# A change to a kernel

A Trainium2 kernel in Tile for eight cores. Each change is traced through the code before it is run; then its result is given, and at the end why.

## The inputs

From the reference program:

~~~python
D_MODEL = 1024
BATCH = 1
SEQ = 512
DEPTH = 2
N_MIXERS = 2
N_HGRN_LAYERS = (DEPTH + 1) // 2
N_ATTN_LAYERS = DEPTH // 2
HGRN_EXPAND = 128
HGRN_HEADS = D_MODEL // HGRN_EXPAND
HGRN_HEAD_K = HGRN_EXPAND
HGRN_HEAD_V = D_MODEL // HGRN_HEADS
HGRN_CHUNK = 32
ATTN_HEAD_DIM = 64
ATTN_HEADS = D_MODEL // (2 * ATTN_HEAD_DIM)
ATTN_BLOCK = 128
ROPE_THETA = 10000.0
MOE_GROUPS = 4
MOE_EXPERTS_PER_GROUP = 8
MOE_EXPERTS = MOE_GROUPS * MOE_EXPERTS_PER_GROUP
MOE_TOP_K = 2
MOE_FF = D_MODEL // 2
MOE_BLOCK = 256
DEEPNORM_ALPHA = (2 * DEPTH) ** 0.25
DEEPNORM_BETA = (8 * DEPTH) ** -0.25
NORM_EPS = 1e-5
kernel_name = "hybrid_hgrn2_diffattn_hmoe_deepnorm"
_drawn_inputs = setup_float32
def setup_float32(seed: int = 0) -> dict:
    key = jax.random.key(0)
    ks = jax.random.split(key, 24)
    D, F, E = D_MODEL, MOE_FF, MOE_EXPERTS
    nrm = lambda k, shape, s: jax.random.normal(k, shape, jnp.float32) * s
    hgrn_w_in = nrm(ks[6], (N_HGRN_LAYERS, D, 4 * D), D ** -0.5)
    hgrn_w_in = hgrn_w_in.at[:, :, 2 * D:3 * D].multiply(DEEPNORM_BETA)
    attn_w_in = nrm(ks[10], (N_ATTN_LAYERS, D, 3 * D), D ** -0.5)
    attn_w_in = attn_w_in.at[:, :, 2 * D:].multiply(DEEPNORM_BETA)
    return {
        "x": nrm(ks[0], (BATCH, SEQ, D), 1.0),
        "c": nrm(ks[1], (BATCH, D), 1.0),
        "ada_w": nrm(ks[2], (DEPTH, D, 6 * D), 0.5 * D ** -0.5),
        "ada_b": nrm(ks[3], (DEPTH, 6 * D), 0.02),
        "ln_g": 1.0 + nrm(ks[4], (DEPTH, 2, D), 0.02),
        "ln_b": nrm(ks[5], (DEPTH, 2, D), 0.02),
        "hgrn_w_in": hgrn_w_in,
        "hgrn_w_out": nrm(ks[7], (N_HGRN_LAYERS, D, D), DEEPNORM_BETA * D ** -0.5),
        "hgrn_lb": nrm(ks[8], (N_HGRN_LAYERS, HGRN_HEADS * HGRN_HEAD_K), 0.5),
        "hgrn_norm_w": 1.0 + nrm(ks[9], (N_HGRN_LAYERS, HGRN_HEAD_V), 0.02),
        "attn_w_in": attn_w_in,
        "attn_w_out": nrm(ks[11], (N_ATTN_LAYERS, D, D), DEEPNORM_BETA * D ** -0.5),
        "attn_lambda": nrm(ks[12], (N_ATTN_LAYERS, 4, ATTN_HEAD_DIM), 0.1),
        "attn_subln_w": 1.0 + nrm(ks[13], (N_ATTN_LAYERS, 2 * ATTN_HEAD_DIM), 0.02),
        "router_g_w": nrm(ks[14], (DEPTH, D, MOE_GROUPS), D ** -0.5),
        "router_g_b": nrm(ks[15], (DEPTH, MOE_GROUPS), 0.01),
        "router_e_w": nrm(ks[16], (DEPTH, D, E), D ** -0.5),
        "router_e_b": nrm(ks[17], (DEPTH, E), 0.01),
        "moe_w1": nrm(ks[18], (DEPTH, E, D, F), D ** -0.5),
        "moe_w3": nrm(ks[19], (DEPTH, E, D, F), D ** -0.5),
        "moe_w2": nrm(ks[20], (DEPTH, E, F, D), DEEPNORM_BETA * F ** -0.5),
    }
def setup_float32(seed=0):
    import zlib
    import numpy as np
    out = dict(_drawn_inputs(seed))
    spreads = {}
    factors = {'ada_b': 4.767,
     'hgrn_norm_w': 146.846,
     'attn_lambda': 8.0,
     'attn_subln_w': 110.116,
     'router_g_b': 198.155,
     'router_e_b': 168.593}
    for name, (base, spread) in spreads.items():
        noise = np.random.default_rng([zlib.crc32(name.encode()), seed]).standard_normal(out[name].shape)
        drawn = base * np.exp(spread * noise) if base else spread * noise
        out[name] = __import__('jax').numpy.asarray(drawn.astype(out[name].dtype))
    for name, factor in factors.items():
        out[name] = (out[name] * factor).astype(out[name].dtype)
    return out
def setup_inputs():
    return {k: jnp.asarray(v).astype(jnp.bfloat16) for k, v in setup_float32(0).items()}
~~~

## The kernel

This version passes the check below. Parts that the changes do not touch are left out, as marked.

~~~python
import math
import numpy as np
import ml_dtypes
from concourse import mybir
import concourse.bass as bass
from concourse.dve_ops import TENSOR_MUL_SAT
from concourse.kernels.custom_comms.mesh import tile_mesh_allgather_device, tile_mesh_alltoall_device
AF = mybir.ActivationFunctionType
ALU = mybir.AluOpType
AX = mybir.AxisListType
# ... lines 11 to 16 stand in the diff
BIG = 3.0e38
LINIT = 0.8 - 0.6 * math.exp(-0.3)
LEVELS = (1, 2, 4, 8, 16, 32, 64)
LNEXP = "natural_log_exp_and_others"
def input_shard_spec():
    A = ("core_a", "core_b", "hbm")
    F4 = ("core_a", "core_b")
    return {"c": (None, A), "ada_w": (None, A, None),
            "moe_w1": (None, None, None, F4), "moe_w3": (None, None, None, F4),
            "moe_w2": (None, None, F4, None)}
def _consts():
    parts, off = [], {}
    pos = 0
    def add(name, a):
        nonlocal pos
        a = np.asarray(a, np.float32)
        off[name] = (pos, a.shape[1])
        pos += a.shape[1]
        parts.append(a)
    add("ident", np.eye(128))
    add("ones", np.ones((128, 128)))
# ... lines 38 to 44 left out
    add("tri", t[:, None] < t[None, :])
# ... lines 46 to 56 left out
    return np.concatenate(parts, 1).astype(ml_dtypes.bfloat16), off
# ... lines 58 to 61 left out
def _body(tc, ins, outs):
    nc = tc.nc
    V, S_, T, GP = nc.vector, nc.scalar, nc.tensor, nc.gpsimd
    cnp, coff = _consts()
    NC0 = 256
    cdram = nc.inline_tensor(cnp, name="consts")
    p_ = np.arange(128)[:, None]
    slot_np = (64 * (p_ // 16) + p_ % 16 + 16 * np.arange(4)[None, :] + 1).astype(np.float32)
    sdram = nc.inline_tensor(slot_np, name="slots")
    with tc.sbuf_pool(name="sb", bufs=1) as sb, tc.sbuf_pool(name="ex", bufs=4) as ex:
        pid = nc.partition_id()
        consts = sb.tile([128, cnp.shape[1]], BF, name="consts_sb")
        def C(name):
            o, n = coff[name]
            return consts[:, o:o + n]
        ident = C("ident")
# ... lines 78 to 84 stand in the diff
        vA = sb.tile([128, 66], F32, name="vA")
        vK = sb.tile([128, 2, 4, 8], F32, name="vK")
        wrb = [sb.tile([128, 8, 40], BF, name="wrb%d" % i) for i in range(2)]
        rb = [sb.tile([64, 40], BF, name="rb%d" % i) for i in range(2)]
        lp = sb.tile([128, 256], BF, name="lp")
        for i in range(2):
            GP.memset(wrb[i][:, :, 4:8], 0.0)
            GP.memset(rb[i][:, 4:8], -3.0e38)
        slotid = sb.tile([128, 4], F32, name="slotid")
        xoA = sb.tile([128, 8, 64], F32, name="xoA", tag="xoA", bufs=2)
        awin = sb.tile([128, 8, 3, 128], BF, name="awin")
        og = sb.tile([128, 512], BF, name="og", tag="og")
        PT = sb.tile([128, 4, 512], BF, name="PT", tag="PT")
        vKb = sb.tile([128, 2, 4, 8], BF, name="vKb")
# ... lines 99 to 107 left out
        def bc(v, n=64):
            return v.unsqueeze(2).to_broadcast([128, 8, n])
        ewt = {}
        eslice = bass.ds
# ... lines 112 to 116 left out
        stage = sb.tile([128, 512, 8], BF, name="stage")
# ... lines 118 to 127 left out
        def load_up(i, g):
            h4 = (pid & 1) * 4
            w1 = ex.tile([128, 4, 8, 128], BF, name="w1")
            w3 = ex.tile([128, 4, 8, 128], BF, name="w3")
            w2 = ex.tile([128, 4, 1024], BF, name="w2")
            ewt[i, g] = (w1, w3, w2)
            for a in range(0, 4, 2):
                e = bass.ds(h4 + (g * 8 + a), 2)
                pdma(w1[:, a:a + 2, :, :].rearrange("p e k f -> p e (k f)"), ins["moe_w1"][i, e, :, :].rearrange("e (p k) f -> p e (k f)", p=128), w1[0:1, a, 0, 0:1])
                pdma(w3[:, a:a + 2, :, :].rearrange("p e k f -> p e (k f)"), ins["moe_w3"][i, e, :, :].rearrange("e (p k) f -> p e (k f)", p=128), w3[0:1, a, 0, 0:1])
        def load_down(i, g):
            h4 = (pid & 1) * 4
            w2 = ewt[i, g][2]
            for a in range(0, 4, 2):
                e = bass.ds(h4 + (g * 8 + a), 2)
                pdma(w2[:, a:a + 2, :], ins["moe_w2"][i, e, :, :].rearrange("e f d -> f e d"), w2[0:1, a, 0:1])
        def warm(ps, n, tag="warm"):
            wp = ps.tile([128, 256], F32, name="warm", tag=tag)
            for _ in range(n):
                T.matmul(wp[:], ident, consts[:, 0:256], start=True, stop=True)
        with tc.sbuf_pool(name="hpo", bufs=1) as ho:
# ... lines 149 to 152 left out
            with tc.sbuf_pool(name="ip", bufs=1) as ip:
# ... lines 154 to 175 left out
                def modpart(mps, lhs, out):
# ... lines 177 to 181 left out
                    S_.copy(hi[:, :n], p[:, :n, 0])
# ... lines 183 to 185 left out
                def alt(i, a, off):
                    v = aw[i, a][:, off:off + 1024].rearrange("r (p k) -> r k p", k=8)
# ... lines 188 to 190 left out
                tile_mesh_allgather_device(tc, mAall[:], mA[:], "R p f -> S p R f", replica_groups=G)
                GP.memset(stage[:], 0.0)
                for s in (1, 0, 2, 3):
                    if s == 1:
                        gate(mA[0:1, 0:1])
                    nc.sync.dma_start(out=win[:, :, s, :], in_=ins["hgrn_w_in"][0, :, bass.ds(pid * 128 + s * 1024, 128)].rearrange("(k p) f -> p k f", p=128))
# ... lines 197 to 218 left out
                for q in range(4):
                    for h in range(2):
                        p = ps.tile([128, 4, 128], BF, name="xtp", tag="xtp", bufs=2)
                        for a in range(4):
                            dt = h * 4 + a
                            T.transpose(p[:, a, :], x_sb[:, q, dt * 128:(dt + 1) * 128], ident)
                        if h:
                            V.tensor_copy(xT[:, 4:8, q * 128:(q + 1) * 128], p[:])
                        else:
                            S_.copy(xT[:, 0:4, q * 128:(q + 1) * 128], p[:])
                vB = sb.tile([128, 96], F32, name="vB")
                pv2 = ps.tile([128, 96], BF, name="pv2", tag="pv")
                T.transpose(pv2[:], vecB[:], ident[0:96, 0:96])
                V.tensor_copy(vB[:], pv2[:])
                V.tensor_reduce(mod[:, 0:16], mAall[:].rearrange("p r f -> p f r"), axis=AX.X, op=ALU.add)
                V.tensor_tensor(mod[:, 0:16], mod[:, 0:16], vB[:, 0:16], op=ALU.add)
                V.tensor_scalar(mod[:, 8:16], mod[:, 8:16], 1.0, None, op0=ALU.add)
                for dt in range(8):
                    if dt % 3 == 2:
                        S_.activation(hT[:, dt, :], xT[:, dt, :], AF.Identity, bias=mod[:, dt:dt + 1], scale=mod[:, 8 + dt:9 + dt])
# ... lines 239 to 250 left out
                S_.activation(KK[:], zp[:], AF.Sigmoid, scale=-1.0)
                V.tensor_scalar(xoA[:], xT[:, :, bass.ds(pid * 64, 64)], ALPHA, None, op0=ALU.mult)
                qp = proj(0)
                qb = ho.tile([128, 512], BF, name="qb", tag="qb")
                S_.copy(qb[:], qp[:])
# ... lines 256 to 262 left out
                S_.copy(vb[:], vp[:])
# ... lines 264 to 266 left out
                    sl = slice(q * 128, (q + 1) * 128)
                    T.matmul(pd[:, q, :], KK[:, sl], qb[:, sl], start=True, stop=True)
                ad = ho.tile([128, 4, 128], BF, name="ad", tag="ad")
                V.tensor_tensor(ad[:], pd[:], ident.unsqueeze(1).to_broadcast([128, 4, 128]), op=ALU.mult)
                pv = ps.tile([128, 66], BF, name="pv", tag="pv")
                T.transpose(pv[:], vecA[:], ident[0:66, 0:66])
                S_.copy(vA[:], pv[:])
                gp_ = proj(3)
                gs = ho.tile([128, 512], F32, name="gs", tag="gs")
                S_.activation(gs[:], gp_[:], AF.Sigmoid)
                S_.preload_act_table_set(LNEXP)
                gw = ho.tile([128, 512], F32, name="gw", tag="gw")
                V.scalar_tensor_tensor(gw[:], gp_[:], vA[:, 64:65], gs[:], op0=ALU.mult, op1=ALU.mult)
                mB0 = ho.tile([128, 48], F32, name="mB0")
# ... lines 281 to 287 stand in the diff
                    else:
                        V.tensor_reduce(mBs[:, 48:112], mB1all[:].rearrange("p r f -> p f r"), axis=AX.X, op=ALU.add)
                def finish_mod_p(i):
                    for dst, so, n in (((16, 0, 16), (32, 24, 16)), ((48, 48, 16), (64, 64, 16), (80, 88, 16)))[i]:
                        GP.tensor_tensor(mod[:, dst:dst + n], mBs[:, so:so + n], vB[:, dst:dst + n], op=ALU.add)
                    for o in ((32,), (56, 80))[i]:
                        GP.tensor_scalar(mod[:, o:o + 8], mod[:, o:o + 8], 1.0, None, op0=ALU.add)
                    GP.tensor_copy(vK[:, i], vKb[:, i])
                    for c, so in (((0, 16), (1, 40)), ((0, 80), (1, 104)))[i]:
                        GP.tensor_tensor(modK[:, i, c, :], mBs[:, so:so + 8], vK[:, i, c, :], op=ALU.add)
                    GP.tensor_scalar(modK[:, i, 1, :], modK[:, i, 1, :], 1.0, None, op0=ALU.add)
            Ks, Wp, cs, bb = [], [], [], []
            def combine(a, b, sc, sh, nm):
                A = sb.tile([128, 8], F32, name=nm + "A")
                B = sb.tile([128, 8], F32, name=nm + "B")
                GP.tensor_tensor(A[:], a, sc, op=ALU.mult)
                GP.tensor_tensor(B[:], b, sc, op=ALU.mult)
                GP.tensor_tensor(B[:], B[:], sh, op=ALU.add)
                return A, B
            def combineA(a, b, nm):
                A = sb.tile([128, 8], F32, name=nm + "A")
                B = sb.tile([128, 8], F32, name=nm + "B")
                GP.tensor_scalar(A[:], a, ALPHA, None, op0=ALU.mult)
                GP.tensor_scalar(B[:], b, ALPHA, None, op0=ALU.mult)
                return A, B
            wfs, prs, Bs = {}, {}, {}
            def router_prep_p(i):
                KA, KB = combine(vK[:, i, 2, :], vK[:, i, 3, :], modK[:, i, 1, :], modK[:, i, 0, :], "k%d" % i)
                A, B = combine(LNG(i, 0), LNB(i, 0), M(i, 4), M(i, 3), "s%d" % i)
                Ks.append((KA, KB))
                wf = sb.tile([128, 8, 40], F32, name="wf", tag="wf")
                GP.tensor_copy(wf[:], wrb[i][:])
                W = sb.tile([128, 8, 40], F32, name="Wp%d" % i)
                GP.tensor_tensor(W[:], wf[:], A[:].unsqueeze(2).to_broadcast([128, 8, 40]), op=ALU.mult)
                Wp.append(W)
                wfs[i], Bs[i] = wf, B
            def router_prep_t(ps, i):
# ... lines 325 to 327 left out
                for k in range(8):
                    T.matmul(pr_[:, 1, :], B[:, k:k + 1].to_broadcast([128, 64]), wf[:, k, :], start=(k == 0), stop=(k == 7))
# ... lines 330 to 339 left out
            if True:
# ... lines 341 to 346 left out
                load_up(0, 0)
                nc.sync.dma_start(out=lp[:], in_=ins["attn_lambda"][0:1, :, :].rearrange("o a b -> o (a b)").partition_broadcast(128))
                if True:
                    for q in range(4):
                        T.matmul(oT[:, q * 128:(q + 1) * 128], vb[:, q, :], ad[:, q, :], start=(q == 0), stop=False, skip_group_check=True)
                    for h in LEVELS:
                        if h == 4:
                            modpart(ps, std(0, 1) + alt(0, 1, 1024), mB0[:, 0:24])
                        if h == 8:
                            modpart(ps, std(0, 2) + alt(0, 2, 0), mB0[:, 24:48])
                            b0 = tc.collective(replica_groups=G, shared_outs=[mB0all[:]], sems=1)
                            c0 = b0.__enter__()
                            bcast_ag(c0, 0, mB0all[:], mB0[:], "R p f -> S p R f")
# ... lines 360 to 367 left out
                        V.tensor_tensor(al[:], pl[:], C("m%d" % h).unsqueeze(1).to_broadcast([128, 4, 64]), op=ALU.mult)
                        for q in range(4):
                            T.matmul(OV[:, q, :, 1, :], vb[:, q, :], al[:, q, :], start=False, stop=False, skip_group_check=True)
# ... lines 371 to 374 left out
                        V.tensor_tensor(Q2, Q2, FV[:, :, 0].unsqueeze(2).to_broadcast([128, nb, h]), op=ALU.mult)
                        GP.tensor_tensor(K2, K2, FV[:, :, 1].unsqueeze(2).to_broadcast([128, nb, h]), op=ALU.mult)
# ... lines 377 to 383 left out
                    S_.copy(a1[:], p1[:])
                    for a, (i, j) in enumerate(((1, 0), (3, 2))):
                        T.matmul(oT[:, i * 128:(i + 1) * 128], vb[:, j, :], a1[:, a, :], start=False, stop=False, skip_group_check=True)
# ... lines 387 to 392 left out
                    S_.copy(a2[:], p2[:])
                    for j in range(2):
                        T.matmul(oT[:, 256:512], vb[:, j, :], a2[:, j, :], start=False, stop=(j == 1), skip_group_check=True)
# ... lines 396 to 403 left out
                    for hh in range(2):
# ... lines 405 to 407 left out
                        T.matmul(ss[:], ones, sq[:, hs], start=True, stop=True)
                        sss.append(ss)
                    router_prep_t(ps, 0)
                    for hh in range(2):
                        hs = slice(hh * 256, hh * 256 + 256)
                        S_.activation(rs[:, hs], sss[hh][:], AF.Ln, bias=epsT[:], scale=1.0 / 128)
                        S_.activation(rs[:, hs], rs[:, hs], AF.Exp, scale=-0.5)
# ... lines 415 to 422 left out
                def outproj(i, og, wo, xoA, r, nwarm):
                    oall = sb.tile([128, 8, 64], BF, name="oall", tag="oall")
                    so = [oall[:]] + ([mB1all[:]] if i == 0 else [])
                    with tc.collective(replica_groups=G, shared_outs=so, sems=len(so)) as cc:
                        inc = cc.remote_dma_broadcast_einops(oall[:], og[:].rearrange("p (s f) -> p s f", s=8), remote_sem=cc.sems[0], rearrange="R p S f -> S p R f")
                        if i == 0:
                            bcast_ag(cc, 1, mB1all[:], mB1[:], "R p f -> S p R f")
                        cc.wait_inc(cc.sems[0], inc, acquire=[oall[:]])
                        if i == 0:
                            cc.wait_inc(cc.sems[1], 16, acquire=[mB1all[:]])
                    if i == 0:
                        gate(oall[0:1, 0, 0:1])
                        load_down(0, 0)
                    with tc.psum_pool(name="psC", bufs=1) as ps:
                        warm(ps, nwarm)
                        for dt in range(8):
# ... lines 439 to 441 left out
                            V.scalar_tensor_tensor(r[:, dt, :], yp[:, 0:64], M(i, 2)[:, dt:dt + 1], xoA[:, dt, :], op0=ALU.mult, op1=ALU.add)
                outproj(0, og, wout[0], xoA, r, 3)
                X1 = [combineA(LNG(i, 0), LNB(i, 0), "x1%d" % i) for i in range(2)]
                X2 = combineA(LNG(0, 1), LNB(0, 1), "x2")
        def ln_rows(ps, r, W=None):
# ... lines 447 to 454 left out
            for k in range(8):
                T.matmul(st[:, 36:37], rbf[:, k, :], ones[:, 0:1], start=(k == 0), stop=(k == 7))
            for k in range(8):
                T.matmul(st[:, 37:38], sqb[:, k, :], ones[:, 0:1], start=(k == 0), stop=(k == 7))
            for k in range(8):
                T.transpose(tr[:, k * 128:(k + 1) * 128], rbf[:, k, :], ident)
            if W is not None:
# ... lines 462 to 467 left out
            mu, m2, va, rs, nm = (sm[:, j:j + 1] for j in range(5))
            V.tensor_scalar(mu, st[:, 36:37], 1.0 / 1024, None, op0=ALU.mult)
            V.tensor_tensor(m2, mu, mu, op=ALU.mult)
            V.scalar_tensor_tensor(va, st[:, 37:38], 1.0 / 1024, m2, op0=ALU.mult, op1=ALU.subtract)
            V.tensor_scalar(va, va, 0.0, EPS, op0=ALU.max, op1=ALU.add)
            S_.activation(rs, va, AF.Ln)
            S_.activation(rs, rs, AF.Exp, scale=-0.5)
            V.scalar_tensor_tensor(nm, mu, -1.0, rs, op0=ALU.mult, op1=ALU.mult)
            return tr, st2, mu, rs, nm
        def send_rows(tr, mu, rs, nm, zall):
            zr = norm_rows(tr, mu, rs, nm)
            tile_mesh_allgather_device(tc, zall[:], zr[:], "R (q p) f -> S (R p) q f", sizes={"q": 4}, replica_groups=G)
        def norm_rows(tr, mu, rs, nm):
            zr = sb.tile([64, 1024], BF, name="zr", tag="zr")
            S_.activation(zr[:, 0:512], tr[:, 0:512], AF.Identity, bias=nm, scale=rs)
            V.tensor_scalar(zr[:, 512:1024], tr[:, 512:1024], mu, rs, op0=ALU.subtract, op1=ALU.mult)
            return zr
# ... lines 485 to 493 stand in the diff
                    zinc = bcast_ag(cc, 0, zall[:], zr[:], "R (q p) f -> S (R p) q f", sizes={"q": 4})
                    L = sb.tile([64, 40], F32, name="L", tag="L")
                    t_ = sb.tile([64, 40], F32, name="t_", tag="t_")
                    V.scalar_tensor_tensor(t_[:], cs[i][:], nm, bb[i][:], op0=ALU.mult, op1=ALU.add)
                    V.scalar_tensor_tensor(L[:], lg[:, 0:40], rs, t_[:], op0=ALU.mult, op1=ALU.add)
                    gx = sb.tile([64, 8], F32, name="gx", tag="gx")
                    gi = sb.tile([64, 8], mybir.dt.uint32, name="gi", tag="gi")
                    V.max(gx[:], L[:, 0:8])
                    V.max_index(gi[:], gx[:], L[:, 0:8])
                    gif = sb.tile([64, 1], F32, name="gif", tag="gif")
# ... lines 504 to 509 stand in the diff
                    gsum = sb.tile([64, 1], F32, name="gsum", tag="gsum")
                    S_.activation(ge[:], L[:, 0:4], AF.Exp, bias=gn[:], accum_out=gsum[:])
                    es = sb.tile([64, 4, 8], F32, name="es", tag="es")
                    V.tensor_tensor(es[:], L[:, 8:40].rearrange("p (g c) -> p g c", g=4), goh[:].unsqueeze(2).to_broadcast([64, 4, 8]), op=ALU.mult)
                    el = sb.tile([64, 8], F32, name="el", tag="el")
                    V.tensor_reduce(el[:], es[:].rearrange("p g c -> p c g"), axis=AX.X, op=ALU.add)
                    top = sb.tile([64, 8], F32, name="top", tag="top")
                    V.max(top[:], el[:])
                    tn = sb.tile([64, 1], F32, name="tn", tag="tn")
                    V.tensor_scalar(tn[:], top[:, 0:1], -1.0, None, op0=ALU.mult)
                    pe = sb.tile([64, 8], F32, name="pe", tag="pe")
                    S_.activation(pe[:], el[:], AF.Exp, bias=tn[:])
                    pw = sb.tile([64, 8], F32, name="pw", tag="pw")
                    den = sb.tile([64, 1], F32, name="den", tag="den")
                    V.scalar_tensor_tensor(pw[:], el[:], top[:, 1:2], pe[:], op0=ALU.is_ge, op1=ALU.mult)
# ... lines 525 to 533 stand in the diff
                    cc.wait_inc(cc.sems[0], zinc, acquire=[zall[:]])
                    cc.wait_inc(cc.sems[1], winc, acquire=[wall[:]])
                if i == 0:
                    gate(wall[0:1, 0, 0:1])
                    for g in range(1, 4):
                        load_up(0, g)
                        load_down(0, g)
                    for s in range(3):
                        pdma(awin[:, :, s, :], ins["attn_w_in"][0, :, bass.ds(pid * 128 + s * 1024, 128)].rearrange("(k p) f -> p k f", p=128), awin[0:1, 0, s, 0:1])
# ... lines 543 to 584 stand in the diff
                    e.move_shape([s1], [[(1, rg)]])
                    regs[nm, g] = s1
                    if strided:
# ... lines 588 to 646 stand in the diff
                        v8, a8 = regs["V8", g], regs["S8", g]
                        for dt in range(8):
                            p = ps.tile([128, 512], F32, name="ro", tag="ro", bufs=3)
                            for j in range(4):
                                T.matmul(p[:].shape_from_register(tr_), w2[:, j, dt * 128:(dt + 1) * 128], acts[g][:, j, :].shape_from_register(tr_), start=(j == 0), stop=(j == 3))
                            if dt % 2:
# ... lines 653 to 702 stand in the diff
                    rp_ = ps.tile([128, 512], F32, name="rp_")
                    rv = rp_[:].rearrange("m (r q j) -> m r q j", r=8, q=4)
# ... lines 705 to 711 stand in the diff
                    warm(ps, 12)
                    yv = yrecv[:].rearrange("p r (f k) -> p r k f", k=8)
                    for dt in range(8):
                        yp = ps.tile([128, 512], F32, name="yp2", tag="yp2", bufs=4)
                        for rr in range(8):
                            T.matmul(yp[:, 0:64], ident, yv[:, rr, dt, :], start=(rr == 0), stop=(rr == 7))
                        V.scalar_tensor_tensor(rout[:, dt, :], yp[:, 0:64], M(i, 5)[:, dt:dt + 1], xo[:, dt, :], op0=ALU.mult, op1=ALU.add)
            return rout
        def mid():
            finish_mod_p(1)
            router_prep_p(1)
            H2.append(combine(LNG(0, 1), LNB(0, 1), M(1, 1), M(1, 0), "h2"))
        H2 = []
        r = moe(0, r, mid, 14)
        with tc.sbuf_pool(name="ap", bufs=1) as ap:
            wout1 = ap.tile([128, 8, 1024], BF, name="wout1")
            zall2 = ap.tile([128, 4, 1024], BF, name="zall2")
            with tc.psum_pool(name="psM", bufs=1) as ps:
                tr, _, mu, rs, nm = ln_rows(ps, r)
                send_rows(tr, mu, rs, nm, zall2)
# ... lines 732 to 734 left out
            for g in (2, 3):
                load_up(1, g)
                load_down(1, g)
# ... lines 738 to 741 left out
            V.tensor_reduce(lsum[:], lpm[:], axis=AX.X, op=ALU.add)
# ... lines 743 to 750 left out
            xo2 = sb.tile([128, 8, 64], F32, name="xo2", tag="xoA", bufs=2)
            og = sb.tile([128, 512], BF, name="og2", tag="og")
            with tc.psum_pool(name="psF", bufs=1) as ps:
# ... lines 754 to 757 left out
                for k in range(8):
# ... lines 759 to 763 left out
                    else:
                        S_.activation(hall[:, k, :], p[:], AF.Identity, bias=HB[:, k:k + 1], scale=HA[:, k:k + 1])
                pj, tbs = [], []
                for s in range(2):
# ... lines 768 to 771 left out
                    S_.copy(tb[:], p[:])
# ... lines 773 to 777 left out
                    for tb in tbs:
                        p2 = ps.tile([128, 512], F32, name="arot", tag="hg", bufs=3)
                        T.matmul(p2[:], C("rot"), tb[:], start=True, stop=True)
# ... lines 781 to 787 left out
                for s in range(2):
                    ro = ap.tile([128, 512], BF, name="ro%d" % s)
                    V.tensor_tensor(ro[:], tbs[s][:], C("cos"), op=ALU.mult)
                    rb_ = ap.tile([128, 512], BF, name="rb_", tag="rb_", bufs=2)
                    V.tensor_tensor(rb_[:], p2s[s][:], C("sin"), op=ALU.mult)
                    V.tensor_tensor(ro[:], ro[:], rb_[:], op=ALU.add)
                    rp.append(ro)
                S_.copy(vtb[:], p[:])
                vtp = ps.tile([128, 4, 128], BF, name="vtp", tag="vtp")
                for q in range(4):
                    T.transpose(vtp[:, q, :], vtb[:, q * 128:(q + 1) * 128], ident)
                vb = ap.tile([128, 4, 128], BF, name="avb", tag="vb")
                S_.copy(vb[:], vtp[:])
                qr, kr = rp
            with tc.psum_pool(name="psH", bufs=1) as ps:
# ... lines 803 to 806 left out
                def score(q):
                    n = (q + 1) * 128
                    out = []
                    for m in range(2):
                        sp = ps.tile([128, 512], F32, name="sp", tag="sp", bufs=6)
                        ms = slice(m * 64, m * 64 + 64)
                        T.matmul(sp[:, :n], qr[ms, q * 128:q * 128 + 128], kr[ms, :n], start=True, stop=False, skip_group_check=True)
                        T.matmul(sp[:, n - 128:n], ident, C("neg"), start=False, stop=True, skip_group_check=True)
                        mx = ap.tile([128, 1], F32, name="mx", tag="mx", bufs=8)
                        V.reduce_max(mx[:], sp[:, :n], axis=AX.X)
# ... lines 817 to 819 left out
                        S_.activation(pb[:, :n], sp[:, :n], AF.Exp, bias=mx[:], scale=0.125, accum_out=sm[:])
                        out.append((pb, sm))
                    return out
                def mix(q, parts):
# ... lines 824 to 831 left out
                    for j in range(q + 1):
                        T.transpose(tp[:, j * 128:(j + 1) * 128], ab[:, j * 128:(j + 1) * 128], ident)
                    at = ap.tile([128, 512], BF, name="at", tag="at", bufs=2)
                    S_.copy(at[:, :n], tp[:, :n])
# ... lines 836 to 845 left out
                def norm(q0, q1):
# ... lines 847 to 849 left out
                    T.matmul(ss[:, :n], ones, sq[:, qs], start=True, stop=True)
                    S_.activation(rs[:, qs], ss[:, :n], AF.Ln, bias=epsT[:], scale=1.0 / 128)
                    S_.activation(rs[:, qs], rs[:, qs], AF.Exp, scale=-0.5)
# ... lines 853 to 864 left out
                V.tensor_copy(Pm2[:], PT[:, :, bass.ds(pid * 64, 64)])
# ... lines 866 to 868 left out
                xs = ps.tile([128, 8, 64], F32, name="xs2", tag="xs2")
                for k in range(8):
                    for q in range(4):
                        T.matmul(xs[:, k, :], zall2[:, q, k * 128:(k + 1) * 128], Pm2[:, q, :], start=(q == 0), stop=(q == 3))
                V.tensor_tensor(xo2[:], xs[:], bc(X2[0][:]), op=ALU.mult)
                V.tensor_tensor(xo2[:], xo2[:], bc(X2[1][:]), op=ALU.add)
# ... lines 875 to 877 left out
        with tc.sbuf_pool(name="fp", bufs=1) as fp, tc.psum_pool(name="psG", bufs=1) as ps:
# ... lines 879 to 882 left out
            tr, _, mu, rs, nm = ln_rows(ps, r)
# ... lines 884 to 890 left out
            tile_mesh_allgather_device(tc, fall[:], zr[:], "R (q p) f -> S (R p) q f", sizes={"q": 4}, replica_groups=G)
            warm(ps, 62)
            for t in range(4):
                fo = fp.tile([128, 1024], BF, name="fo", tag="fo", bufs=4)
                for h in range(2):
# ... lines 896 to 900 left out
                    else:
                        S_.copy(fo[:, 0:512], p[:])
                nc.sync.dma_start(out=outs[0][0, t * 128:(t + 1) * 128, :], in_=fo[:])
~~~

## The check

Each version is built for the chip and then run in the instruction-level simulator with its race detector on. The run must end, and the outputs must be finite and agree with the reference within bounds. A version can fail by a data race, a semaphore race, a deadlock, NaN or inf, wrong values, a read of memory that it has not written, or a refusal by the build. The simulator fills memory that was never written with NaN and refuses most reads of bytes that still belong to an earlier tile. Tile gives a tile its slot at its first write; tiles of one tag take their slots in the order in which the code first writes them, while other ready work may be reordered; a deadlock over slots is found when the kernel is built.

## Change 1, to the kernel above

~~~diff
--- before.py
+++ after.py
@@ -11,6 +11,7 @@
 BF = mybir.dt.bfloat16
 F32 = mybir.dt.float32
 I32 = mybir.dt.int32
+F16 = mybir.dt.float16
 G = [list(range(8))]
 ALPHA = 4 ** 0.25
 EPS = 1e-5
@@ -78,7 +79,7 @@
         ones = C("ones")
         onesf = sb.tile([128, 128], F32, name="onesf")
         GP.memset(onesf[:], 1.0)
-        iota1 = sb.tile([128, 512], F32, name="iota1")
+        iota1 = sb.tile([128, 512], F16, name="iota1")
         GP.iota(iota1[:], [[1, 512]], base=1, channel_multiplier=0, allow_small_or_imprecise_dtypes=True)
         mod = sb.tile([128, 96], F32, name="mod")
         modK = sb.tile([128, 2, 2, 8], F32, name="modK")
@@ -281,7 +282,7 @@
                 mB0all = ho.tile([128, 8, 48], F32, name="mB0all")
                 mBs = sb.tile([128, 112], F32, name="mBs")
                 mB1 = sb.tile([128, 64], F32, name="mB1")
-                mB1all = sb.tile([128, 8, 64], F32, name="mB1all")
+                mB1all = sb.tile([128, 8, 64], F32, name="mB1all", tag="xoA", bufs=2)
                 def finish_mod_v(i):
                     if i == 0:
                         V.tensor_reduce(mBs[:, 0:48], mB0all[:].rearrange("p r f -> p f r"), axis=AX.X, op=ALU.add)
@@ -485,9 +486,9 @@
         def moe(i, r, mid, nwarm):
             rout = sb.tile([128, 8, 64], F32, name="rout", tag="r2")
             with tc.sbuf_pool(name="mp", bufs=1) as mp:
-                zall = mp.tile([128, 4, 1024], BF, name="zall")
-                wt = sb.tile([64, 36], BF, name="wt", tag="wt")
-                wall = mp.tile([128, 4, 36], BF, name="wall")
+                zall = mp.tile([128, 4, 1024], BF, name="zall", tag="xw", bufs=2)
+                wt = sb.tile([64, 16], BF, name="wt", tag="wt")
+                wall = mp.tile([128, 4, 16], BF, name="wall")
                 with tc.collective(replica_groups=G, shared_outs=[zall[:], wall[:]], sems=2) as cc, tc.psum_pool(name="psL", bufs=1) as ps:
                     tr, lg, mu, rs, nm = ln_rows(ps, r, Wp[i])
                     zr = norm_rows(tr, mu, rs, nm)
@@ -504,6 +505,8 @@
                     V.tensor_scalar(gif[:], gi[:, 0:1], 1.0, None, op0=ALU.add)
                     goh = sb.tile([64, 4], F32, name="goh", tag="goh")
                     V.tensor_scalar(goh[:], iota1[0:64, 0:4], gif[:], None, op0=ALU.is_equal)
+                    V.tensor_scalar(wt[:, 12:16], iota1[0:64, 0:4], gif[:], None, op0=ALU.is_gt)
+                    V.tensor_copy(wt[:, 8:12], goh[:])
                     gn = sb.tile([64, 1], F32, name="gn", tag="gn")
                     S_.mul(gn[:], gx[:, 0:1], -1.0)
                     ge = sb.tile([64, 4], F32, name="ge", tag="ge")
@@ -525,9 +528,7 @@
                     V.reduce_sum(den[:], pw[:], axis=AX.X)
                     V.tensor_tensor(den[:], den[:], gsum[:], op=ALU.mult)
                     V.reciprocal(den[:], den[:])
-                    V.tensor_scalar(pw[:], pw[:], den[:], None, op0=ALU.mult)
-                    V.tensor_tensor(wt[:, 0:32].rearrange("p (g c) -> p g c", g=4), pw[:].unsqueeze(1).to_broadcast([64, 4, 8]), goh[:].unsqueeze(2).to_broadcast([64, 4, 8]), op=ALU.mult)
-                    V.tensor_copy(wt[:, 32:36], goh[:])
+                    V.tensor_scalar(wt[:, 0:8], pw[:], den[:], None, op0=ALU.mult)
                     winc = bcast_ag(cc, 1, wall[:], wt[:], "R (q p) f -> S (R p) q f", sizes={"q": 4})
                     if i == 0:
                         finish_mod_v(1)
@@ -543,42 +544,38 @@
                 with tc.psum_pool(name="psW", bufs=1) as ps:
                     warm(ps, nwarm)
                 S_.preload_act_table_set("silu_and_others")
-                xg = mp.tile([128, 8, 512], BF, name="xg", tag="xg")
+                xs = mp.tile([128, 8, 1024], BF, name="xs")
+                V.memset(xs[:, :, 512:1024], 0.0)
                 ycomp = mp.tile([128, 1024, 8], BF, name="ycomp")
-                key = mp.tile([128, 4, 4], F32, name="key")
+                gTs = mp.tile([128, 1024], BF, name="gTs")
+                V.memset(gTs[:, 512:1024], 0.0)
                 rank = mp.tile([128, 4], F32, name="rank")
+                P = mp.tile([128, 4, 512], BF, name="P", tag="act", bufs=2)
+                ci = mp.tile([1, 8], I32, name="ci")
                 h4 = (pid & 1) * 4
-                goh = wall[:, :, 32:36]
-                regs = {}
+                goh = wall[:, :, 8:12]
+                lt = wall[:, :, 12:16]
+                wm = mp.tile([128, 4, 32, 4], BF, name="wm")
+                GP.tensor_copy(wm[:], wall[:, :, bass.ds(h4, 4)].unsqueeze(2).to_broadcast([128, 4, 32, 4]))
+                regs, offr = {}, {}
                 with tc.psum_pool(name="psR", bufs=1) as ps:
-                    cum = ps.tile([128, 5, 4], F32, name="cum")
-                    for q in range(4):
-                        T.matmul(cum[:, 4, :], ones, goh[:, q, :], start=(q == 0), stop=(q == 3))
-                    for q in range(4):
-                        T.matmul(cum[:, q, :], C("tri"), goh[:, q, :], start=True, stop=(q == 0))
+                    cum = ps.tile([128, 6, 4], F32, name="cum")
+                    for q in range(4):
+                        T.matmul(cum[:, 0:4, :], ones, lt[:, q, :].unsqueeze(1).to_broadcast([128, 4, 4]), start=(q == 0), stop=False, skip_group_check=True)
+                    for q in range(4):
                         for q2 in range(q):
-                            T.matmul(cum[:, q, :], ones, goh[:, q2, :], start=False, stop=(q2 == q - 1))
-                    cnt = mp.tile([128, 4], F32, name="cnt")
-                    ci = mp.tile([1, 8], I32, name="ci")
+                            T.matmul(cum[:, q, :], ones, goh[:, q2, :], start=False, stop=False, skip_group_check=True)
+                        T.matmul(cum[:, q, :], C("tri"), goh[:, q, :], start=False, stop=True, skip_group_check=True)
+                    for a, v in ((4, goh), (5, lt)):
+                        for q in range(4):
+                            T.matmul(cum[:, a, :], ones, v[:, q, :], start=(q == 0), stop=(q == 3), skip_group_check=True)
+                    key = mp.tile([128, 4, 4], F32, name="key")
+                    V.scalar_tensor_tensor(key[:], cum[:, 0:4, :], 1.0, goh, op0=ALU.add, op1=ALU.mult)
+                    V.tensor_reduce(rank[:], key[:], axis=AX.X, op=ALU.add)
+                    for q in range(4):
+                        V.tensor_scalar(P[:, q, :], iota1[:], rank[:, q:q + 1], None, op0=ALU.is_equal)
                     V.tensor_scalar(ci[:, 0:4], cum[0:1, 4, :], 1.0, None, op0=ALU.max)
-                    V.tensor_copy(cnt[:], cum[:, 4, :])
-                    V.scalar_tensor_tensor(key[:], cum[:, 0:4, :], 1.0, goh, op0=ALU.add, op1=ALU.mult)
-                    off = mp.tile([128, 4], F32, name="off")
-                    def offsets():
-                        V.memset(off[:, 0:1], 0.0)
-                        for g in range(3):
-                            V.tensor_tensor(off[:, g + 1:g + 2], off[:, g:g + 1], cnt[:, g:g + 1], op=ALU.add)
-                        V.tensor_scalar(ci[:, 4:8], off[0:1, :], 8.0, None, op0=ALU.mult)
-                        tmp = mp.tile([128, 4, 4], F32, name="rktmp")
-                        V.tensor_tensor(tmp[:], goh, off[:].unsqueeze(1).to_broadcast([128, 4, 4]), op=ALU.mult)
-                        V.tensor_tensor(tmp[:], tmp[:], key[:], op=ALU.add)
-                        V.tensor_reduce(rank[:], tmp[:], axis=AX.X, op=ALU.add)
-                wms = {}
-                def make_wm(g):
-                    w = mp.tile([128, 4, 32, 4], BF, name="wm", tag="wm", bufs=2)
-                    GP.tensor_copy(w[:], wall[:, :, bass.ds(h4 + 8 * g, 4)].unsqueeze(2).to_broadcast([128, 4, 32, 4]))
-                    wms[g] = w
-                make_wm(0)
+                    V.tensor_copy(ci[:, 4:8], cum[0:1, 5, :])
                 def load_regs(nm, e, g, strided):
                     rg = e.value_load(ci[0:1, g:g + 1], min_val=1, max_val=512)
                     s1 = e.shape_register(g)
@@ -588,59 +585,68 @@
                         s8 = e.shape_register(4 + g)
                         e.move_shape([s8], [[(8, rg)]])
                         regs[nm + "8", g] = s8
-                offr = {}
-                PG = {}
-                def make_P(g):
-                    P = mp.tile([128, 4, 512], BF, name="P", tag="P", bufs=2)
-                    vr = regs["V", g]
-                    for q in range(4):
-                        V.tensor_scalar(P[:, q, :].shape_from_register(vr), iota1[:].shape_from_register(vr), key[:, q, g:g + 1], None, op0=ALU.is_equal)
-                    PG[g] = P
-                def load_off(g):
-                    offr[g] = (V if g == 3 else GP).value_load(ci[0:1, 4 + g:5 + g], min_val=0, max_val=4096)
+                def load_off(nm, e, g):
+                    offr[nm, g] = e.value_load(ci[0:1, 4 + g:5 + g], min_val=0, max_val=512)
+                xws, gws = {0: xs[:, :, 0:512]}, {0: gTs[:, 0:512]}
+                acts = {}
+                def window(g):
+                    load_off("V", V, g)
+                    xw = mp.tile([128, 8, 512], BF, name="xw", tag="xw", bufs=2)
+                    V.tensor_copy(xw[:], xs[:, :, bass.ds(offr["V", g], 512)])
+                    xws[g] = xw[:]
+                def window_g(g):
+                    gw_ = mp.tile([128, 512], BF, name="gw_", tag="gw_", bufs=1)
+                    V.tensor_copy(gw_[:], gTs[:, bass.ds(offr["V", g], 512)])
+                    gws[g] = gw_[:]
                 with tc.psum_pool(name="psD", bufs=1) as ps:
-                    def gather(g):
-                        tr_, vr, ar = regs["T", g], regs["V", g], regs["S", g]
-                        for k in range(8):
-                            p = ps.tile([128, 512], F32, name="ro", tag="ro", bufs=3)
-                            lh = zall[:].rearrange("t q (p k) -> t q k p", k=8)
-                            for q in range(4):
-                                T.matmul(p[:].shape_from_register(tr_), lh[:, q, k, :], PG[g][:, q, :].shape_from_register(tr_), start=(q == 0), stop=(q == 3))
-                            KA, KB = Ks[i]
-                            if k % 2:
-                                V.tensor_scalar(xg[:, k, :].shape_from_register(vr), p[:].shape_from_register(vr), KA[:, k:k + 1], KB[:, k:k + 1], op0=ALU.mult, op1=ALU.add)
-                            else:
-                                S_.activation(xg[:, k, :].shape_from_register(ar), p[:].shape_from_register(ar), AF.Identity, bias=KB[:, k:k + 1], scale=KA[:, k:k + 1])
-                    acts = {}
+                    lh = zall[:].rearrange("t q (p k) -> t q k p", k=8)
+                    KA, KB = Ks[i]
+                    for k in range(8):
+                        p = ps.tile([128, 512], F32, name="ro", tag="ro", bufs=3)
+                        for q in range(4):
+                            T.matmul(p[:], lh[:, q, k, :], P[:, q, :], start=(q == 0), stop=(q == 3))
+                        if k % 2:
+                            V.tensor_scalar(xs[:, k, 0:512], p[:], KA[:, k:k + 1], KB[:, k:k + 1], op0=ALU.mult, op1=ALU.add)
+                        else:
+                            S_.activation(xs[:, k, 0:512], p[:], AF.Identity, bias=KB[:, k:k + 1], scale=KA[:, k:k + 1])
+                        if k == 2:
+                            load_regs("V", V, 0, True)
+                            load_regs("S", S_, 0, True)
+                        if k == 4:
+                            load_regs("S", S_, 1, True)
+                            for g in range(4):
+                                load_regs("T", T, g, False)
+                    gp_ = ps.tile([128, 512], F32, name="gp_", tag="gb", bufs=1)
+                    for q in range(4):
+                        T.matmul(gp_[:], wm[:, q].rearrange("p a b -> p (a b)"), P[:, q, :], start=(q == 0), stop=(q == 3))
+                    S_.copy(gTs[:, 0:512], gp_[:])
                     def up(g):
                         w1, w3, _ = ewt[i, g]
                         tr_, vr, ar = regs["T", g], regs["V", g], regs["S", g]
-                        act = mp.tile([128, 4, 512], BF, name="act", tag="act", bufs=1)
+                        act = mp.tile([128, 4, 512], BF, name="act", tag="act", bufs=2)
                         acts[g] = act
-                        if g < 3:
-                            make_wm(g + 1)
-                        gp_ = ps.tile([128, 512], F32, name="gp_", tag="gb", bufs=1)
-                        for q in range(4):
-                            T.matmul(gp_[:].shape_from_register(tr_), wms[g][:, q].rearrange("p a b -> p (a b)"), PG[g][:, q, :].shape_from_register(tr_), start=(q == 0), stop=(q == 3))
-                        gT = mp.tile([128, 512], BF, name="gT", tag="gT", bufs=1)
-                        V.tensor_copy(gT[:].shape_from_register(vr), gp_[:].shape_from_register(vr))
+                        xw, gw_ = xws[g], gws[g]
                         for j in range(4):
                             if j == 0 and g < 3:
                                 load_regs("V", V, g + 1, True)
-                            if j == 2 and g < 3:
-                                make_P(g + 1)
                             h1 = ps.tile([128, 512], F32, name="h1", tag="h1", bufs=2)
                             h3 = ps.tile([128, 512], F32, name="h3", tag="h3", bufs=2)
                             gb = ps.tile([128, 512], F32, name="gb", tag="gb", bufs=1)
                             for h, w in ((h1, w1), (h3, w3)):
                                 for k in range(8):
-                                    T.matmul(h[:].shape_from_register(tr_), w[:, j, k, :], xg[:, k, :].shape_from_register(tr_), start=(k == 0), stop=(k == 7))
-                            T.matmul(gb[:].shape_from_register(tr_), ident[:, j:j + 1].to_broadcast([128, 128]), gT[:].shape_from_register(tr_), start=True, stop=True)
+                                    T.matmul(h[:].shape_from_register(tr_), w[:, j, k, :], xw[:, k, :].shape_from_register(tr_), start=(k == 0), stop=(k == 7))
+                            T.matmul(gb[:].shape_from_register(tr_), ident[:, j:j + 1].to_broadcast([128, 128]), gw_.shape_from_register(tr_), start=True, stop=True)
                             s = mp.tile([128, 512], BF, name="s", tag="s", bufs=2)
                             S_.activation(s[:].shape_from_register(ar), h1[:].shape_from_register(ar), AF.Silu)
-                            t = mp.tile([128, 512], BF, name="t", tag="t", bufs=2)
+                            t = mp.tile([128, 512], BF, name="t", tag="t", bufs=1)
                             V.custom_op(TENSOR_MUL_SAT, out=t[:].shape_from_register(vr), in0=h3[:].shape_from_register(vr), in1=s[:].shape_from_register(vr), s0=BIG, s1=-BIG)
                             V.custom_op(TENSOR_MUL_SAT, out=act[:, j, :].shape_from_register(vr), in0=gb[:].shape_from_register(vr), in1=t[:].shape_from_register(vr), s0=BIG, s1=-BIG)
+                            if j == 1 and g < 3:
+                                window(g + 1)
+                        if g < 3:
+                            window_g(g + 1)
+                        if g < 2:
+                            load_regs("S", S_, g + 2, True)
                     def down(g):
                         w2 = ewt[i, g][2]
                         tr_, vr, ar = regs["T", g], regs["V", g], regs["S", g]
@@ -653,50 +659,40 @@
                                 V.tensor_copy(stage[:, :, dt].shape_from_register(v8), p[:].shape_from_register(vr))
                             else:
                                 S_.activation(stage[:, :, dt].shape_from_register(a8), p[:].shape_from_register(ar), AF.Identity)
-                        yf = ycomp[:].rearrange("p s k -> p (s k)")
-                        sf = stage[:].rearrange("p s k -> p (s k)")
-                        (V if g == 3 else GP).tensor_copy(yf[:, bass.ds(offr[g], 4096)] if g else yf[:, 0:4096], sf)
-                    load_regs("V", V, 0, True)
-                    load_regs("T", T, 0, False)
-                    load_regs("S", S_, 0, True)
-                    make_P(0)
-                    load_regs("T", T, 1, False)
-                    gather(0)
-                    load_regs("S", S_, 1, True)
-                    offsets()
-                    for g in range(4):
-                        up(g)
-                        if g == 0 and mid is not None:
-                            mid()
-                        if g:
-                            load_off(g)
-                        if g < 3:
-                            gather(g + 1)
-                            if g < 2:
-                                load_regs("S", S_, g + 2, True)
-                                load_regs("T", T, g + 2, False)
+                        if g in (1, 2) and not (g == 2):
+                            load_off("G", GP, g)
+                        if g < 2:
+                            GP.tensor_copy(ycomp[:, bass.ds(offr["G", g], 512), :] if g else ycomp[:, 0:512, :], stage[:])
                         else:
-                            S_.preload_act_table_set(LNEXP)
-                            Pm = mp.tile([128, 4, 64], BF, name="Pm")
-                            im = mp.tile([128, 64], F32, name="im")
-                            V.tensor_copy(im[:], iota1[:, bass.ds(pid * 64, 64)])
-                            for q in range(4):
-                                V.tensor_scalar(Pm[:, q, :], im[:], rank[:, q:q + 1], None, op0=ALU.is_equal)
-                        down(g)
-                        if i == 0 and g < 2:
-                            load_up(1, g)
-                            load_down(1, g)
-                yrecv = mp.tile([128, 8, 512], BF, name="yrecv", tag="xg")
+                            V.tensor_copy(ycomp[:, bass.ds(offr["V", g], 512), :], stage[:])
+                    xo = sb.tile([128, 8, 64], F32, name="xo", tag="xoA", bufs=2)
+                    XA, XB = X1[i]
+                    xsp = ps.tile([128, 8, 64], F32, name="xsp", tag="ro", bufs=3)
+                    for k in range(8):
+                        for q in range(4):
+                            T.matmul(xsp[:, k, :], zall[:, q, k * 128:(k + 1) * 128], P[:, q, bass.ds(pid * 64, 64)], start=(q == 0), stop=(q == 3))
+                    V.tensor_tensor(xo[:], xsp[:], bc(XA[:]), op=ALU.mult)
+                    V.tensor_tensor(xo[:], xo[:], bc(XB[:]), op=ALU.add)
+                    up(0)
+                    if mid is not None:
+                        mid()
+                    up(1)
+                    down(0)
+                    if i == 0:
+                        load_up(1, 0)
+                        load_down(1, 0)
+                    up(2)
+                    down(1)
+                    if i == 0:
+                        load_up(1, 1)
+                        load_down(1, 1)
+                    up(3)
+                    S_.preload_act_table_set(LNEXP)
+                    down(2)
+                    down(3)
+                yrecv = mp.tile([128, 8, 512], BF, name="yrecv", tag="xw", bufs=2)
                 tile_mesh_alltoall_device(tc, yrecv[:], ycomp[:].rearrange("p s k -> p (s k)")[:, 0:4096].rearrange("p (s f) -> p s f", s=8), replica_groups=G)
                 with tc.psum_pool(name="psE", bufs=1) as ps:
-                    xs = ps.tile([128, 8, 64], F32, name="xs")
-                    xo = sb.tile([128, 8, 64], F32, name="xo", tag="xoA", bufs=2)
-                    XA, XB = X1[i]
-                    for k in range(8):
-                        for q in range(4):
-                            T.matmul(xs[:, k, :], zall[:, q, k * 128:(k + 1) * 128], Pm[:, q, :], start=(q == 0), stop=(q == 3))
-                    V.tensor_tensor(xo[:], xs[:], bc(XA[:]), op=ALU.mult)
-                    V.tensor_tensor(xo[:], xo[:], bc(XB[:]), op=ALU.add)
                     rh = mp.tile([128, 2, 4], BF, name="rh")
                     V.tensor_copy(rh[:, 0, :], rank[:])
                     V.tensor_tensor(rh[:, 1, :], rank[:], rh[:, 0, :], op=ALU.subtract)
@@ -705,7 +701,7 @@
                     for q in range(4):
                         for a in range(2):
                             T.matmul(rv[:, :, q, :], rh[:, a, q:q + 1].to_broadcast([128, 128]), ident, start=(a == 0), stop=(a == 1))
-                    rr_ = mp.tile([128, 512], F32, name="rr_", tag="P", bufs=2)
+                    rr_ = mp.tile([128, 512], F32, name="rr_", tag="act", bufs=2)
                     S_.copy(rr_[:], rp_[:])
                     for q in range(4):
                         V.tensor_scalar(PT[:, q, :], rr_[:], slotid[:, q:q + 1], None, op0=ALU.is_equal)
~~~

### Trace

1. The hunks, in order.
 - `F16` is defined.
 - `iota1` becomes fp16, 2048 to 1024 bytes per partition.
 - `mB1all` joins tag `xoA` (2 slots of 2 KiB).
 - `zall` joins tag `xw` (2 slots). `wt` and `wall` shrink from 36 to 16 columns.
 - `wt[:, 12:16]` takes an `is_gt` mask and `wt[:, 8:12]` the one-hot.
 - `wt[:, 0:8]` takes the plain in-group weights.
 - New `xs`, `gTs`, one `P` (tag `act`), one `wm`, and `cum` with 6 rows. `rank` and `ci` come from `cum`.
 - One gather of all 512 sorted slots replaces four. `window` and `window_g` copy 512 columns at a register offset.
 - `act` gets 2 buffers and `t` 1. `ycomp` copies move between GP and V. `xo` is computed early. The order becomes up 0, up 1, down 0, up 2, down 1, up 3, down 2, down 3.
 - `yrecv` joins `xw`, and `rr_` joins `act`.

2. `iota1` in fp16. The values are 1..512, and integers up to 2048 are exact in fp16. The iota carries `allow_small_or_imprecise_dtypes=True`. The compares run in fp32 on the vector engine, as the Trainium skill says, against fp32 `gif` and `rank`. Closed by the value range.

3. Tag `xoA`. Does `mB1all` meet a live slot? First writes run: `xoA` slot 0, `mB1all` slot 1 in the collective of `outproj(0)`, then `xo` of `moe(0)` in slot 0. Slot 0's last reader is the `xoA[:, dt, :]` add in `outproj(0)`, issued before. Next, `xo2` takes slot 1, last read by `finish_mod_v(1)`, which stands inside the routing collective. Then `xo` of `moe(1)` takes slot 0, whose readers end `moe(0)`. Every release precedes its new writer.

4. `wt` coverage. Columns 12:16, 8:12 and 0:8 make all 16. For a token of group 2, `gif` is 3: one-hot at column 2, and `is_gt` of 1,2,3,4 against 3 gives 0,0,0,1. So column g of `lt` counts a token whose group is below g. Summed over 512 tokens, that is the group offset.

5. `cum` by hand. The first matmul writes `cum[:, 0:4, :]` with `start` at q=0 only: 16 columns, bits set. The next three add, leaving off[g] in all four rows. For q=0 only `tri` is added. For q=3 three `ones` terms and `tri` are added. Then `cum[:, 4, :]` starts with `start=True`. Does this damage rows 0 to 3? The Trainium skill's PSUM page says a `first_mm` clears bits over the bank, not data. No later matmul adds to rows 0..3, and PE matmuls finish in order. Row 5 starts after row 4 is complete. The sums stand.

6. `rank` is the one-hot selection of `cum + 1`: offset + earlier tokens of the group + 1, a permutation of 1..512. `P[:, q, :]` therefore has exactly one 1 per column. The gather fills `xs[:, k, 0:512]` for all eight k, odd k by V and even k by S_. The tail 512:1024 is memset. A window with offset 512 ends at 1024, within the tile and written. The same holds for `gTs`, written by `S_.copy` and the memset.

7. Gate weights. `wm[:, q]` flattens to column 4a+b, so output partition m carries expert h4 + m%4. `ident[:, j:j + 1]` picks partition j, for j 0..3. Group masking has gone. Does a neighbour's row leak? A window's columns past the count belong to the next group, but `tr_` and `vr` limit each matmul and vector operation to the count. With a zero count the shape is 1 and one foreign row is computed into slot 0 of `stage`. The following group overwrites it from the same offset; when the last group is empty it lands at slot 512, outside the sent 4096 elements.

8. `ycomp`. Copies of 512 slots go to offsets 0, off1, off2, off3 in rising order, each later one overwriting the previous tail. The end is at most 512+512=1024. `stage` was memset in full, so tails are finite. `down(1)` loads `offr["G", 1]` under `g in (1, 2) and not (g == 2)`, before its use. `down(2)` and `down(3)` use `offr["V", 2]` and `["V", 3]`, loaded by `window`. Copies by GP and V overlap in bytes, which Tile orders from the tile access history.

9. Tag `xw`: `zall` s0, `xw` of group 1 s1, group 2 s0, group 3 s1, `yrecv` s0. Group 2's window is in `up(1)`; `zall`'s last reads are the `xsp` matmuls, emitted before `up(0)`. Group 3's window is in `up(2)`, after every read by `up(1)`. `yrecv` follows `up(2)`. No cycle appears.

10. Tag `act`: `P` s0, act0 s1, act1 s0, act2 s1, act3 s0, `rr_` s1. `P`'s readers (gather, `gp_`, `xsp`) precede `up(0)`. act2 needs `down(0)`, emitted before `up(2)`. act3 needs `down(1)`, emitted before `up(3)`. `rr_` needs `down(2)`. `gw_` has one buffer: `window_g(2)` stands after the j loop of `up(1)`, the last reader of group 1's copy. Had it stood at j=1 beside `window`, the single slot would have blocked; it does not.

11. PSUM in `psD`: `ro` 3, `gb` 1, `h1` 2, `h3` 2, eight banks. `xsp` is 2 KiB under `ro`; `gp_` uses `gb`. In `xsp`, each k's `start` comes after the preceding k's sum is complete. Fits exactly.

12. Registers. T loads all four groups at k=4 of the gather. S_ loads 0 and 1, then 2 and 3 at the ends of `up(0)` and `up(1)`. V loads 0 at k=2 and g+1 at j=0. Indices g and 4+g are distinct, so `down(0)` after `up(1)` still has its own shapes.

13. Operands. `P[:, q, bass.ds(pid * 64, 64)]` is a matmul moving operand at a register offset. The offset is a whole element count and the last core ends at 512. The printed use of `pid` elsewhere is on V, GP and DMA; `nc.partition_id()` carries no engine restriction in the code. The window copies start at any 2-byte element, which the alignment rule of the Trainium skill's SBUF page allows.

14. Space. `xs` adds 16 KiB and `gTs` plus `gw_` less `gT` 2 KiB. Removals: `act` and `P` together 4, `mB1all` 2, `iota1`, `wm` and `t` 1 each, plus `Pm` and `im`. `zall` with `xg` was 16 and stays 16. Net growth is about 8 KiB. The total cannot be formed, since tiles on left-out lines count.

15. Expert weights: `load_up(1, 0)` follows `down(0)`, and `load_up(1, 1)` follows `down(1)`, so the slots of (0,0) and (0,1) have had all their readers issued.

16. Forecast: no fault was met. The riskiest new access is the `window` read at a register offset, closed by the memset of columns 512:1024. What remains open is the 8 KiB growth and the register-offset operand on the tensor engine. A pass is expected.

Verdict before the run: it passes the check (chance of passing: 77 in 100).

### Result

The version passed the check.

## Why change 1 passed

A near version deadlocked:

~~~text
concourse.bass_interp.DeadlockException: Deadlock detected!
Tile gw__1543 (needed by I-1545, InstTensorCopy from kernel.py::597) is waiting for a slot of tag 'gw_' (without tag= or offset=, a tile's tag is its name) of pool 'mp' (bufs=1); all of that tag's slots are held by gw__1367.
Tile gb_1573 (needed by I-1590, InstMatmult from kernel.py::636) is waiting for a slot of tag 'gb' (without tag= or offset=, a tile's tag is its name) of pool 'psD' (bufs=1); all of that tag's slots are held by gb_1548.
[cut]
~~~

From that version to this one:

~~~diff
--- before.py
+++ after.py
@@ -593,8 +593,10 @@
                     load_off("V", V, g)
                     xw = mp.tile([128, 8, 512], BF, name="xw", tag="xw", bufs=2)
+                    V.tensor_copy(xw[:], xs[:, :, bass.ds(offr["V", g], 512)])
+                    xws[g] = xw[:]
+                def window_g(g):
                     gw_ = mp.tile([128, 512], BF, name="gw_", tag="gw_", bufs=1)
-                    V.tensor_copy(xw[:], xs[:, :, bass.ds(offr["V", g], 512)])
                     V.tensor_copy(gw_[:], gTs[:, bass.ds(offr["V", g], 512)])
-                    xws[g], gws[g] = xw[:], gw_[:]
+                    gws[g] = gw_[:]
                 with tc.psum_pool(name="psD", bufs=1) as ps:
                     lh = zall[:].rearrange("t q (p k) -> t q k p", k=8)
@@ -642,4 +644,6 @@
                             if j == 1 and g < 3:
                                 window(g + 1)
+                        if g < 3:
+                            window_g(g + 1)
                         if g < 2:
                             load_regs("S", S_, g + 2, True)
~~~

The easiest place to break is the single slot of `gw_` (`bufs=1`). Inside `up(g)`, the `gb` matmul of every j from 0 to 3 reads `gw_`, which is `gws[g]`. The copy for group g+1 therefore may be written only after the j=3 matmul of group g.

Here `window(g + 1)` at j=1 writes only `xw`, which has two slots. `window_g(g + 1)` stands after the j loop, so its `V.tensor_copy(gw_[:], ...)` follows all four reads.

The near version wrote `gw_` inside `window`, at j=1. Its message says that `gw__1543` waits for the slot held by `gw__1367`, and that `gb_1573` waits for the slot held by `gb_1548`. The cycle is this. The `gw_` copy waits on V for the `gb` matmuls of j=2 and j=3, which still read the old tile. The j=3 matmul, I-1590, waits for the one `gb` slot, which the tile of j=2 holds. That slot is freed by V's `TENSOR_MUL_SAT` of j=2 into `act`, which the code places on V after the copy. The numbers fit: `gb_1548` follows the copy I-1545, and `gb_1573` is 25 later, which is the 5 tiles and 20 instructions of one j.

For g=0, `gws[0]` is `gTs[:, 0:512]` and holds no `gw_` slot, so the first conflict comes in `up(1)`. The rule comes from the message: when all of a tag's slots are held, a new tile of that tag waits until a slot is released.

The trace in hindsight. The forecast was right. Step 10 decided it: it found that `window_g(2)` comes after the last reader of group 1's copy and that a place at j=1 would have blocked.

False, step 6: `P[:, q, :]` does not have one 1 per column. It has one 1 per row, since each of its 128 tokens has one rank, and a column has its single 1 in only one of the four q. The gather sums over q, so its result stands.

Step 14 holds on a recount. A `wm` tile takes 4*32*4*2 = 1024 bytes, two slots before and one now, so 1 KiB goes. Before, `act` 4 plus two `P` 8 made 12 KiB; now two slots make 8, so 4 goes.

The pass settles the space doubt of step 14, whose total rested on left-out lines, and the build's acceptance of the register-offset operand of step 13. It settles nothing about the chip.

To carry over. When a one-slot tile is refilled inside a software-pipelined loop, check that the refill is issued after the last iteration that reads the old tile, above all where the refill's engine also frees another one-slot tag.
